# A change to a kernel

A Trainium2 kernel in Tile for eight cores. Each change is traced through the code before it is run; then its result is given, and at the end why.

## The inputs

From the reference program:

~~~python
D_MODEL = 1024
BATCH = 1
SEQ = 512
DEPTH = 1
PLE_DIM = 256
N_HEADS = 8
HEAD_DIM = 64
N_KV_HEADS = 2
HEADS_PER_GROUP = N_HEADS // N_KV_HEADS
L_CMP = 32
D_STRIDE = 16
CMP_HIDDEN = 256
L_SLC = 64
N_SEL = 16
WINDOW = 512
Q_BLOCK = 128
N_BUCKETS = 32
MAX_EXACT = N_BUCKETS // 2
MAX_DISTANCE = 128
D_CONV = D_MODEL // 2
CONV_WIDTH = 31
D_FF = 2816
FFN_CONV_WIDTH = 3
EPS = 1e-6
NEG = -1e30
FORCE = 1e4
N_CONV_IN = 2 * D_CONV
N_Q = N_HEADS * HEAD_DIM
N_KV = 6 * N_KV_HEADS * HEAD_DIM
N_NSA_GATE = 3 * N_HEADS
N_MERGE = 2 * D_MODEL
N_IN = N_CONV_IN + N_Q + N_KV + N_NSA_GATE + N_MERGE
kernel_name = "hybrid_conformer_nsa_gated_block"
_first_inputs = setup_float32
_narrow_inputs = setup_float32
~~~

The reference program's inputs, by name, type and shape, before any split over the cores:

~~~text
x: bfloat16 [1, 512, 1024]
p: bfloat16 [1, 1, 512, 256]
rel_bias: bfloat16 [32, 8]
norm_mix: bfloat16 [1, 1024]
w_in: bfloat16 [1, 1024, 4376]
conv_dw_w: bfloat16 [1, 31, 512]
conv_dw_b: bfloat16 [1, 512]
conv_ln_g: bfloat16 [1, 512]
conv_ln_b: bfloat16 [1, 512]
w_conv_out: bfloat16 [1, 512, 1024]
cmp_pe_k: bfloat16 [1, 32, 64]
cmp_pe_v: bfloat16 [1, 32, 64]
w_ck1: bfloat16 [1, 2048, 256]
w_ck2: bfloat16 [1, 256, 64]
w_cv1: bfloat16 [1, 2048, 256]
w_cv2: bfloat16 [1, 256, 64]
w_attn_out: bfloat16 [1, 512, 1024]
w_out: bfloat16 [1, 1024, 1024]
norm_ffn: bfloat16 [1, 1024]
w_up: bfloat16 [1, 1024, 5632]
ffn_dw_w: bfloat16 [1, 3, 5632]
ffn_dw_b: bfloat16 [1, 5632]
w_down: bfloat16 [1, 2816, 1024]
norm_ple: bfloat16 [1, 1024]
w_ple_gate: bfloat16 [1, 1024, 1024]
w_ple: bfloat16 [1, 256, 1024]
norm_final: bfloat16 [1024]
~~~

## The kernel

This version passes the check below. Parts that the changes do not touch are left out, as marked.

~~~python
import numpy as np
import ml_dtypes
from concourse import mybir
import concourse.bass as bass
BF = mybir.dt.bfloat16
F32 = mybir.dt.float32
FR = mybir.dt.float32r
ALU = mybir.AluOpType
ACTF = mybir.ActivationFunctionType
AX = mybir.AxisListType
GROUPS = [list(range(8))]
W8 = ("core_a", "core_b", "hbm")
W4 = ("core_b", "hbm")
EPS = 1e-6
def input_shard_spec():
    return {
        "p": (None, None, W8, None),
        "rel_bias": (None, W8),
        "conv_dw_w": (None, None, W8),
        "conv_dw_b": (None, W8),
        "conv_ln_g": (None, W8),
        "conv_ln_b": (None, W8),
        "w_ck1": (None, None, W4),
        "w_cv1": (None, None, W4),
        "w_ck2": (None, W4, None),
        "w_cv2": (None, W4, None),
        "w_down": (None, W8, None),
    }
def _bias_onehot():
# ... lines 30 to 39 left out
    oh[32, dist < 0] = 1.0
    return oh
def kernel(tc, ins, outs):
    nc = tc.nc
    out = outs[0]
    x = ins["x"]
    bf = ml_dtypes.bfloat16
    pp_ = np.arange(128)
# ... lines 48 to 55 left out
    MULT, ADD, SUB, MAX, POW = ALU.mult, ALU.add, ALU.subtract, ALU.max, ALU.pow
    V, A, P, T, S = nc.vector, nc.scalar, nc.gpsimd, nc.tensor, nc.sync
    def stt(out, in0, s, in1, op0, op1, eng=None, **kw):
        return (eng or V).scalar_tensor_tensor(out=out, in0=in0, scalar=s, in1=in1, op0=op0, op1=op1, **kw)
    def ts(out, in0, s1, s2=None, op0=MULT, op1=None, eng=None):
        if s2 is None:
            return (eng or V).tensor_scalar(out=out, in0=in0, scalar1=s1, scalar2=None, op0=op0)
        else:
            return (eng or V).tensor_scalar(out=out, in0=in0, scalar1=s1, scalar2=s2, op0=op0, op1=op1)
    def tt(out, in0, in1, op, eng=None):
        return (eng or V).tensor_tensor(out=out, in0=in0, in1=in1, op=op)
    with tc.sbuf_pool(name="sb", bufs=1) as pool, \
            tc.tile_pool(name="ps", bufs=1, space=bass.MemoryType.PSUM) as psp, \
            tc.tile_pool(name="dr", bufs=1, space=bass.MemoryType.DRAM) as drp:
        def sb(shape, dt, name, tag=None):
            return pool.tile(shape, dt, name=name, tag=tag or name)
        def pg(shape, dt, name):
            return psp.tile(shape, dt, name=name, tag="g", bufs=7)
        wps = psp.tile([128, 512], F32, name="wps", tag="w", bufs=1)
        def warm(lhs, rhs, n):
            for _ in range(n):
                T.matmul(wps[0:lhs.shape[1], 0:rhs.shape[1]], lhs, rhs, start=True, stop=True)
        def gate(dma, inst):
            tc.add_manual_dep(dma.ins, inst.ins.name, mybir.DependencyInfo(mybir.DependencyClass.Sync, mybir.DependencyReason.DATA), reason="pace bulk loads")
        def send(sem, dst, src, pattern):
            kw = {"repeat": pattern} if "S" not in pattern.split("->")[0] else {"rearrange": pattern}
            n = cc.remote_dma_broadcast_einops(dst, src, remote_sem=cc.sems[sem], **kw)
            cc.wait_inc(cc.sems[sem], n, acquire=[dst])
        AG, A2A = "R p f -> S p R f", "R p S f -> S p R f"
        mats = sb([128, 448], BF, "mats")
        eye = mats[:, 0:128]
# ... lines 87 to 99 left out
        wz = sb([128, 512], BF, "wz")
        V.memset(wz[:], 0.0)
        V.memset(relc[:], -1e30)
        A.dma_start(out=mats[:], in_=c_mat[:, :])
        A.dma_start(out=st1[:], in_=ins["norm_mix"][0].rearrange("(k p) -> k p", p=128))
# ... lines 105 to 107 left out
        S.dma_start(out=relc[0:32, :], in_=ins["rel_bias"][:, :])
        S.dma_start(out=hot[:], in_=c_hot[:, :])
# ... lines 110 to 112 left out
        pid = nc.partition_id()
# ... lines 114 to 118 left out
        def zt(shape, dt, name, tag=None):
            return zp.tile(shape, dt, name=name, tag=tag or name)
# ... lines 121 to 135 left out
        wc2 = zt([64, 2, 64], FR, "wc2")
# ... lines 137 to 140 left out
        S.dma_start(out=r_q[:, :, 0:64], in_=wi[:, :, bass.ds(pid * 64 + 1024, 64)])
        S.dma_start(out=r_q[:, :, 64:68], in_=wi[:, :, bass.ds(pid * 3 + 2304, 4)])
# ... lines 143 to 146 left out
        P.dma_start(out=st2[0:31, :], in_=ins["conv_dw_w"][0])
        P.dma_start(out=st2[31:32, :], in_=ins["conv_dw_b"][:, :])
        P.dma_start(out=st2[32:33, :], in_=ins["conv_ln_g"][:, :])
        P.dma_start(out=st2[33:34, :], in_=ins["conv_ln_b"][:, :])
        P.dma_start(out=brow[:], in_=ins["conv_dw_b"][:, :])
        P.dma_start(out=st3[:, 0, :], in_=ins["cmp_pe_k"][0])
        P.dma_start(out=st3[:, 1, :], in_=ins["cmp_pe_v"][0])
        xo = sb([128, 512], BF, "xo")
        pr = sb([64, 256], BF, "pr")
        wca = sb([128, 8, 1024], BF, "wca")
# ... lines 157 to 163 left out
        mhalf = sb([128, 4], F32, "mhalf")
        A2 = sb([128, 544], BF, "A2")
        rowv = sb([1, 1040], BF, "rowv")
        scr = drp.tile([1, 1040], BF, name="scr")
        tb = sb([128, 912], BF, "tb")
        gcol = sb([128, 8], F32, "gcol")
        ss = sb([128, 4], F32, "ss")
        junk = sb([128, 1024], BF, "junk", tag="shA")
        junk2 = sb([128, 1024], BF, "junk2", tag="shB")
        rst = sb([128, 4], F32, "rst")
        rsth = sb([128, 4], F32, "rsth")
        dg = sb([128, 4, 128], FR, "dg")
        eye4 = sb([4, 4], FR, "eye4")
        RB = sb([128, 512], F32, "RB")
        pe = sb([128, 32], F32, "pe")
        cw = sb([128, 34], F32, "cw")
        wv = sb([128, 16], BF, "wv")
        lng = sb([128, 2], F32, "lng")
        D = sb([128, 16, 64], BF, "D")
        kk = sb([128, 512], FR, "kk")
        qq = sb([128, 512], FR, "qq")
        za = sb([128, 512], FR, "za")
        vT = sb([128, 512], BF, "vT")
        vv = sb([128, 4, 128], BF, "vv")
        gT = sb([4, 512], FR, "gT")
        gt = sb([128, 4, 4], F32, "gt")
        hx = sb([64, 2, 32], F32, "hx")
        h2 = sb([64, 2, 32], F32, "h2")
        hg = sb([64, 2, 32], FR, "hg")
        ck = sb([64, 96], FR, "ck")
        cka = sb([64, 8, 96], FR, "cka")
        stl = sb([128, 8], F32, "stl")
        sta = sb([128, 8, 8], F32, "sta")
        gid_e = sb([64, 2, 64], FR, "gid_e")
        kc = sb([64, 32], FR, "kc")
        vc = sb([32, 64], BF, "vc")
        cm = sb([128, 4], F32, "cm")
        csum = sb([128, 4], F32, "csum")
        Pc = sb([128, 4, 32], BF, "Pc")
        rc = sb([128, 4], F32, "rc")
        cmask = sb([128, 1], F32, "cmask")
        PcT = sb([32, 4, 128], BF, "PcT")
        mga = sb([128, 8, 2, 64], BF, "mga")
        sred = sb([128, 8], F32, "sred")
        lv = sb([128, 4], F32, "lv")
        nmu = sb([128, 4], F32, "nmu")
        cn = sb([128, 4, 64], BF, "cn")
        ao = sb([128, 512], BF, "ao")
        aoa = sb([128, 8, 64], BF, "aoa")
        PR = [sb([128, 2, 128 * i + 128], BF, "PR%d" % i) for i in range(4)]
        PTs = [sb([128, 2, 128 * i + 128], BF, "PTs%d" % i) for i in range(4)]
        nm = sb([128, 4, 2], F32, "nm")
        sm = sb([128, 4, 2], F32, "sm")
        rs = sb([128, 4, 2], F32, "rs")
        dgs = sb([128, 4, 3, 128], BF, "dgs")
        foldr = sb([128, 128], FR, "foldr")
        hall = [sb([128, 8, 256], BF, "hall%d" % q) for q in range(2)]
        dr_ = [sb([128, 8, 256], BF, "dr%d" % q) for q in range(2)]
        fall = [sb([128, 8, 256], BF, "fall%d" % q) for q in range(2)]
        cc_cm = tc.collective(replica_groups=GROUPS, shared_outs=[t[:] for t in [cka, sta, aoa, mga] + hall + dr_ + fall], sems=11)
        cc = cc_cm.__enter__()
        V.memset(onesf[:], 1.0)
        V.memset(onesb[:], 1.0)
        V.memset(mhalf[:], -0.5)
        V.memset(wv[:], 0.0)
        V.memset(blk[:, :, 31:32].bitcast(F32), 0.0)
        V.memset(ck[:].bitcast(F32), 0.0)
        V.memset(st4[:, 352:384], 0.0)
        V.memset(cmask[:], 1.0)
        V.memset(A2[:], 0.0)
        V.tensor_copy(ones[:], onesf[:])
        V.tensor_copy(foldr[:], mats[:, 192:320])
        V.tensor_copy(eye4[:], eye[0:4, 0:4])
        P.affine_select(out=cmask[:], in_=cmask[:], compare_op=ALU.is_ge, fill=0.0, base=-31, pattern=[[0, 1]], channel_multiplier=1)
        def sq(i, eng):
            if eng is A:
                A.activation(junk[:], xr[:, i, :], ACTF.Square, accum_out=ss[:, i:i + 1])
            else:
                stt(junk2[:], xr[:, i, :], 1.0, xr[:, i, :], MULT, MULT, accum_out=ss[:, i:i + 1])
        sq(0, A)
        pt = pg([128, 8], BF, "ptg")
        T.transpose(pt[:], st1[:], eye[0:8, 0:8])
        V.tensor_copy(gcol[:], pt[:])
        def xt(h, k2):
            pt = pg([128, 2, 256], BF, "ptx")
            for j in range(2):
                for i in range(2):
                    T.transpose(pt[:, j, 128 * i:128 * i + 128], xr[:, 2 * h + i, 128 * (2 * k2 + j):128 * (2 * k2 + j) + 128], eye)
            for j in range(2):
                k = 2 * k2 + j
                if j == 0:
                    ts(xT[:, k, 256 * h:256 * h + 256], pt[:, j], gcol[:, k:k + 1])
                else:
                    A.activation(xT[:, k, 256 * h:256 * h + 256], pt[:, j], ACTF.Copy, scale=gcol[:, k:k + 1])
        for k2 in range(4):
            xt(0, k2)
        pbs = []
        for o, n in ((0, 512), (512, 512), (1024, 16)):
            ps = pg([1, 512], F32, "pbias")
            T.matmul(ps[:, 0:n], relc[:], hot[:, o:o + n], start=True, stop=True)
            pbs.append((ps, o, n))
        for b_, (ps, o, n) in enumerate(pbs):
            (A.copy if b_ != 1 else V.tensor_copy)(rowv[:, o:o + n], ps[:, 0:n])
        P.tensor_copy(w_kk[:, 0:4], r_kk[:, 0:4])
        P.dma_start(out=scr[:, :], in_=rowv[:])
# ... lines 269 to 279 left out
        P.dma_start(out=tb[:], in_=bass.AP(sf.tensor, sf.offset, [[1, 128], [1, 912]]))
        for j in range(2):
            S.dma_start(out=r_v[:, :, j, :], in_=wi[:, :, bass.ds(o64 + (1920 + 256 * j), 64)])
        S.dma_start(out=r_c1[0:64, :, :], in_=ins["w_ck1"][0].rearrange("(l d) h -> d l h", d=64))
        S.dma_start(out=r_c1[64:128, :, :], in_=ins["w_cv1"][0].rearrange("(l d) h -> d l h", d=64))
        S.dma_start(out=r_c2[:, 0, :], in_=ins["w_ck2"][0])
        S.dma_start(out=r_c2[:, 1, :], in_=ins["w_cv2"][0])
        S.dma_start(out=gmt[:], in_=c_gm[bass.ds(pid, 1), :].broadcast_to([128, 2]))
        P.tensor_copy(w_u[:], r_u[:])
        def zmm(wk, name, m=128):
            ps = pg([128, 512], F32, name)
            for k in range(8):
                T.matmul(ps[0:m, :], wk(k), xT[:, k, :], start=k == 0, stop=k == 7)
            return ps
        def fl(w):
            return lambda k: w[:, k].rearrange("p j c -> p (j c)")
# ... lines 296 to 313 left out
        for k in range(8):
# ... lines 315 to 317 left out
            T.matmul(zza[:], fl(w_a)(k), xT[:, k, :], start=k == 0, stop=k == 7)
        ts(rsth[:], rst[:], 0.5)
        A.copy(gT[:], zq[64:68, :])
        A.copy(RB[:], prb[:])
        def bulk(g, out, in_):
            gate(S.dma_start(out=out, in_=in_), g)
        def ld_out(g, q):
            bulk(g, out=wout[:, 2 * q:2 * q + 2, :], in_=ins["w_out"][0].rearrange("(k p) c -> p k c", p=128)[:, 2 * q:2 * q + 2, :])
        bulk(g_q, out=r_m[:], in_=wi[:, :, bass.ds(pid * 256 + 2328, 256)])
        for b_, nm_ in ((0, "w_conv_out"), (64, "w_attn_out")):
            for q in range(4):
                bulk(g_w, out=wca[b_:b_ + 64, 2 * q:2 * q + 2, :], in_=ins[nm_][0].rearrange("(r p) c -> p r c", p=64)[:, 2 * q:2 * q + 2, :])
        P.tensor_copy(w_v[:], r_v[:])
        P.tensor_copy(wc1[:, 0:16], r_c1[:, 0:16])
        tt(kk[:], zkk[:], RB[:], MULT)
        stt(qq[0:64, :], zq[0:64, :], 0.125, RB[0:64, :], MULT, MULT)
        A.copy(qq[64:128, :], qq[0:64, :])
        A.copy(wc1[:, 16:32], r_c1[:, 16:32])
        zzu = zmm(fl(w_u), "zu")
        tt(za[:], zza[:], RB[:], MULT)
        zav = za[:].rearrange("p (c l) -> p c l", l=16)
        for q in range(2):
            tt(blk[:, 16 * q:16 * q + 16, 0:31], zav[:, q:q + 31, :].rearrange("p c l -> p l c"),
               pe[:, 16 * q:16 * q + 16].unsqueeze(2).to_broadcast([128, 16, 31]), ADD)
        P.tensor_copy(wc2[:], r_c2[:])
        tt(D[:], eye2.unsqueeze(1).to_broadcast([128, 16, 64]), wv[:].unsqueeze(2).to_broadcast([128, 16, 64]), MULT, eng=P)
        sps = {}
        def scores(i):
            n = 128 * (i + 1)
            sp = [pg([128, 512], F32, "sps%d" % b) for b in range(2)]
            sps[i] = sp
            for b in range(2):
                T.matmul(sp[b][:, 0:n], qq[64 * b:64 * b + 64, 128 * i:128 * i + 128], kk[64 * b:64 * b + 64, 0:n], start=True, stop=False)
            for b in range(2):
                g = T.matmul(sp[b][:, 0:n], rev, tb[:, 384 - 128 * i:384 - 128 * i + n], start=False, stop=True)
            return g
        def softmax(i):
            n = 128 * (i + 1)
            for b in range(2):
                V.tensor_reduce(out=nm[:, i, b:b + 1], in_=sps[i][b][:, 0:n], axis=AX.X, op=MAX, negate=True)
                A.activation(PR[i][:, b, 0:n], sps[i][b][:, 0:n], ACTF.Exp, bias=nm[:, i, b:b + 1], accum_out=sm[:, i, b:b + 1])
        def scales(i):
            V.reciprocal(rs[:, i, :], sm[:, i, :])
            tt(rs[:, i, :], rs[:, i, :], gt[:, i, 1:3], MULT)
            for b in range(2):
                ts(dgs[:, i, b, :], eye, rs[:, i, b:b + 1])
        def transp(i):
            n = 128 * (i + 1)
            pts = PTs[i]
            if i < 2:
                ps = pg([128, 2, n], F32, "pPT")
                for b in range(2):
                    for j in range(i + 1):
                        T.matmul(ps[:, b, 128 * j:128 * j + 128], PR[i][:, b, 128 * j:128 * j + 128], dgs[:, i, b, :], start=True, stop=True)
                A.copy(pts[:], ps[:])
                return
            for b in range(2):
                ps = pg([128, 512], F32, "pPT")
                for j in range(i + 1):
                    T.matmul(ps[:, 128 * j:128 * j + 128], PR[i][:, b, 128 * j:128 * j + 128], dgs[:, i, b, :], start=True, stop=True)
                (V.tensor_copy if b == 0 else A.copy)(pts[:, b, 0:n], ps[:, 0:n])
        def values(i):
            for b in range(2):
                for j in range(i + 1):
                    T.matmul(po[i // 2][64:128, i % 2, :], vv[:, j, 64 * b:64 * b + 64], PTs[i][:, b, 128 * j:128 * j + 128], start=i % 2 == 0 and b == 0 and j == 0, stop=False)
        def zmerge(j, ps, k0, k1):
            for k in range(k0, k1):
                T.matmul(ps[:], w_m[:, k, 128 * j:128 * j + 128], xT[:, k, :], start=k == 0, stop=k == 7)
        def mergegate(j, ps):
            tmp = sb([128, 512], F32, "mtmp%d" % j, tag="sh" + "CD"[j])
            tt(tmp[:], ps[:], RB[:], MULT)
            A.activation(mgt[:, :, j, :], tmp[:].rearrange("p (s f) -> p s f", s=8), ACTF.Tanh, scale=0.5)
            send(3 + j, mga[:, :, j, :], mgt[:, :, j, :], A2A)
        ph = []
        def hidden(l0, l1):
            for l in range(l0, l1):
                for j in range(2):
                    T.matmul(ph[j][:], wc1[64 * j:64 * j + 64, l, :], blk[64 * j:64 * j + 64, l, :], start=l == 0, stop=l == 31)
        zzv = None
        def vproj(k0, k1):
            for k in range(k0, k1):
                T.matmul(zzv[:], fl(w_v)(k), xT[:, k, :], start=k == 0, stop=k == 7)
        uz = sb([128, 512], F32, "uz", tag="shA")
        tu = sb([64, 512], F32, "tu", tag="shB")
        scores(0)
        pgt = pg([128, 4, 4], F32, "pgt")
        for i in range(4):
            T.matmul(pgt[:, i, :], gT[:, 128 * i:128 * i + 128], eye4[:], start=True, stop=True)
        tt(uz[:], zzu[:], RB[:], MULT)
        A.activation(tu[:], uz[64:128, :], ACTF.Tanh, scale=0.5)
        softmax(0)
        stt(A2[0:64, 32:544], tu[:], 1.0, uz[0:64, :], ADD, MULT)
        P.tensor_copy(A2[64:128, 33:544], A2[0:64, 32:543])
        P.tensor_copy(w_m[:, :, 0:128], r_m[:, :, 0:128])
        for i in range(4):
            A.activation(gt[:, i, :], pgt[:, i, :], ACTF.Tanh, scale=rsth[:, i:i + 1])
        ts(gt[:], gt[:], 0.5, 0.5, MULT, ADD)
        scales(0)
        zzv = pg([128, 512], F32, "zzv")
        ph.extend(pg([64, 32], F32, "ph%d" % j) for j in range(2))
        vproj(0, 2)
        hidden(0, 16)
        vproj(2, 6)
        hidden(16, 32)
        vproj(6, 8)
        for j in range(2):
            V.tensor_copy(hx[:, j, :], ph[j][:])
        tt(h2[:], hx[:], hx[:], MULT)
        ts(h2[:], h2[:], 0.044715, 1.0, MULT, ADD)
        tt(h2[:], h2[:], hx[:], MULT)
        A.activation(h2[:], h2[:], ACTF.Tanh, scale=0.7978845608028654)
        stt(hg[:], h2[:], 1.0, hx[:], ADD, MULT)
        for j in range(2):
            ts(gid_e[:, j, :], eye[0:64, 0:64], gmt[0:64, j:j + 1], eng=P)
        P.tensor_copy(w_m[:, :, 128:256], r_m[:, :, 128:256])
        A.copy(vT[:], zzv[:])
        scores(1)
        softmax(1)
        scores(2)
        pk = pg([64, 96], F32, "pk")
        T.matmul(pk[:, 0:32], wc2[:, 0, :], hg[:, 0, :], start=True, stop=True)
        g_pk = T.matmul(pk[0:32, 32:96], hg[:, 1, :], wc2[:, 1, :], start=True, stop=True)
        A.copy(ck[:, 0:32], pk[:, 0:32])
        A.copy(ck[0:32, 32:96], pk[0:32, 32:96])
        send(0, cka[:], ck[:], AG)
        for h in range(2):
            bulk(g_w, out=xo[64 * h:64 * h + 64, :], in_=x[0, bass.ds(pid * 64, 64), 512 * h:512 * h + 512])
        bulk(g_w, out=pr[:], in_=ins["p"][0, 0])
        ld_out(g_pk, 0)
        softmax(2)
        pcv = pg([128, 4, 64], F32, "pcv")
        def conv(i):
            T.matmul(pcv[:, i, :], onesb[:], brow[:], start=True, stop=False)
            for m in range(16):
                T.matmul(pcv[:, i, :], A2[:, 2 + 2 * m + 128 * i:2 + 2 * m + 128 * i + 128], D[:, m, :], start=False, stop=m == 15)
        for i in range(4):
            conv(i)
        scales(1)
        pvt = pg([128, 4, 128], BF, "pvt")
        for i in range(4):
            T.transpose(pvt[:, i, :], vT[:, 128 * i:128 * i + 128], eye)
        sqt = sb([128, 4, 64], F32, "sqt", tag="shC")
        V.tensor_reduce(out=stl[:, 0:4], in_=pcv[:], axis=AX.X, op=ADD)
        A.activation(sqt[:], pcv[:], ACTF.Square)
        V.tensor_reduce(out=stl[:, 4:8], in_=sqt[:], axis=AX.X, op=ADD)
        send(1, sta[:], stl[:], AG)
        transp(0)
        transp(1)
        for i in range(4):
            A.activation(vv[:, i, :], pvt[:, i, :], ACTF.Copy, scale=rst[:, i:i + 1])
        scales(2)
        pk2 = pg([64, 96], F32, "pk2")
        for r in range(8):
            T.matmul(pk2[:], gid_e[:, r // 4, :], cka[:, r, :], start=r == 0, stop=r == 7)
        A.copy(kc[:], pk2[:, 0:32])
        A.copy(vc[:], pk2[0:32, 32:96])
        g_s3 = scores(3)
        for q in range(1, 4):
            ld_out(g_s3, q)
        for nm_, t in (("norm_ffn", gf), ("norm_ple", gp), ("norm_final", gl)):
            src = ins[nm_]
            for h in range(2):
                v = src[0:1, 512 * h:512 * h + 512] if nm_ != "norm_final" else src[512 * h:512 * h + 512].unsqueeze(0)
                bulk(g_s3, out=t[64 * h:64 * h + 64, :], in_=v.broadcast_to([64, 512]))
        for gv in range(2):
            bulk(g_s3, out=st4[3 * gv:3 * gv + 3, 0:352], in_=ins["ffn_dw_w"][0][:, bass.ds(pid * 352 + 2816 * gv, 352)])
            bulk(g_s3, out=st4[6 + gv:7 + gv, 0:352], in_=ins["ffn_dw_b"][:, bass.ds(pid * 352 + 2816 * gv, 352)])
        wpl = sb([128, 2, 1024], BF, "wpl", tag="xr")
        bulk(g_s3, out=wpl[:], in_=ins["w_ple"][0].rearrange("(k p) c -> p k c", p=128))
        softmax(3)
        pcb = pg([128, 4, 32], F32, "pcb")
        for i in range(4):
            T.matmul(pcb[:, i, :], qq[0:64, 128 * i:128 * i + 128], kc[:], start=True, stop=False)
            T.matmul(pcb[:, i, :], rev, tb[:, 415 - 128 * i:415 - 128 * i + 497:16], start=False, stop=True)
        V.tensor_reduce(out=cm[:], in_=pcb[:], axis=AX.X, op=MAX, negate=True)
        for i in range(4):
            A.activation(Pc[:, i, :], pcb[:, i, :], ACTF.Exp, bias=cm[:, i:i + 1], accum_out=csum[:, i:i + 1])
        V.tensor_reduce(out=sred[:], in_=sta[:].rearrange("p r f -> p f r"), axis=AX.X, op=ADD)
        ts(sred[:], sred[:], 1.0 / 512)
        tt(lv[:], sred[:, 0:4], sred[:, 0:4], MULT)
        stt(lv[:], sred[:, 4:8], EPS, lv[:], ADD, SUB)
        tt(lv[:], lv[:], mhalf[:], POW, eng=P)
        transp(2)
        mgt = sb([128, 8, 2, 64], BF, "mgt", tag="hot")
        po = [pg([128, 2, 128], F32, "po%d" % j) for j in range(2)]
        values(0)
        values(1)
        zm0 = pg([128, 512], F32, "zm0")
        zmerge(0, zm0, 0, 8)
        stt(nmu[:], sred[:, 0:4], -1.0, lv[:], MULT, MULT)
        for i in range(4):
            ts(cn[:, i, :], pcv[:, i, :], lv[:, i:i + 1], nmu[:, i:i + 1], MULT, ADD)
        V.reciprocal(rc[:], csum[:])
        tt(rc[:], rc[:], gt[:, :, 0], MULT)
        tt(rc[:, 0:1], rc[:, 0:1], cmask[:], MULT)
        for i in range(4):
            ts(dgs[:, i, 2, :], eye, rc[:, i:i + 1])
        scales(3)
        values(2)
        pcn = [pg([64, 2, 128], BF, "pcn%d" % j) for j in range(2)]
        for i in range(4):
            T.transpose(pcn[i // 2][:, i % 2, :], cn[:, i, :], eye)
        ppc = [pg([32, 2, 128], F32, "pPc%d" % j) for j in range(2)]
        for i in range(4):
            T.matmul(ppc[i // 2][:, i % 2, :], Pc[:, i, :], dgs[:, i, 2, :], start=True, stop=True)
        V.tensor_copy(PcT[:, 0:2], ppc[0][:])
        A.copy(PcT[:, 2:4], ppc[1][:])
        transp(3)
        mergegate(0, zm0)
        zm1 = pg([128, 512], F32, "zm1")
        zmerge(1, zm1, 0, 8)
        ld = sb([64, 2, 256], F32, "ld", tag="shA")
        th = sb([64, 2, 256], F32, "th", tag="shB")
        for h in range(2):
            A.activation(th[:, h], pcn[h][:].rearrange("p i r -> p (i r)"), ACTF.Tanh, scale=lng[0:64, 0:1], bias=lng[0:64, 1:2])
            ts(ld[:, 1 - h], pcn[1 - h][:].rearrange("p i r -> p (i r)"), lng[0:64, 0:1], lng[0:64, 1:2], MULT, ADD)
        for h in range(2):
            stt(ao[0:64, 256 * h:256 * h + 256], th[:, h], 1.0, ld[:, h], ADD, MULT)
        for i in range(2):
            T.matmul(po[0][64:128, i, :], vc[:], PcT[:, i, :], start=False, stop=i == 1)
        V.tensor_copy(ao[64:128, 0:256], po[0][64:128].rearrange("p i r -> p (i r)"))
        values(3)
        for i in range(2, 4):
            T.matmul(po[1][64:128, i - 2, :], vc[:], PcT[:, i, :], start=False, stop=i == 3)
        A.copy(ao[64:128, 256:512], po[1][64:128].rearrange("p i r -> p (i r)"))
        send(2, aoa[:], ao[:].rearrange("p (s f) -> p s f", s=8), A2A)
        mergegate(1, zm1)
        y0 = sb([128, 8, 64], F32, "y0", tag="shC")
        y1 = sb([128, 8, 64], F32, "y1", tag="shD")
        yT = sb([128, 8, 64], BF, "yT")
        ya, yc = [], []
        for h in range(2):
            yc.append(pg([128, 4, 64], F32, "yc"))
            ya.append(pg([128, 4, 64], F32, "ya"))
            for d in range(4):
                for r in range(8):
                    for b_, ps in ((0, yc[h]), (64, ya[h])):
                        T.matmul(ps[:, d, :], wca[b_:b_ + 64, r, 512 * h + 128 * d:512 * h + 128 * d + 128], aoa[b_:b_ + 64, r, :], start=r == 0, stop=r == 7)
        for h in range(2):
            d = slice(4 * h, 4 * h + 4)
            stt(y1[:, d], mga[:, 2 * h:2 * h + 2].rearrange("p r j f -> p (r j) f"), 1.0, yc[h][:], ADD, MULT)
            stt(y0[:, d], mga[:, 4 + 2 * h:6 + 2 * h].rearrange("p r j f -> p (r j) f"), 1.0, ya[h][:], ADD, MULT)
            g_up = tt(yT[:, d], y1[:, d], y0[:, d], ADD)
        def rowmm(lhs, w, nk, name, kmap=lambda k: k):
            ps = pg([128, 512], F32, name)
            for k in range(nk):
                for h in range(2):
                    T.matmul(ps[64 * h:64 * h + 64, :], lhs[:, k, :], w[:, kmap(k), 512 * h:512 * h + 512], start=k == 0, stop=k == nk - 1)
            return ps
        x1 = sb([128, 512], F32, "x1")
        px = [pg([128, 256], F32, "px1") for _ in range(2)]
        for n in range(2):
            for k in range(8):
                for h in range(2):
                    T.matmul(px[n][64 * h:64 * h + 64, :], yT[:, k, :], wout[:, k, 512 * h + 256 * n:512 * h + 256 * n + 256], start=k == 0, stop=k == 7)
        zp_cm.__exit__(None, None, None)
        with tc.sbuf_pool(name="fp", bufs=1, reuse_waits="tile") as fp:
            def ft(shape, dt, name, tag=None):
                return fp.tile(shape, dt, name=name, tag=tag or name)
            wup = ft([128, 8, 704], BF, "wup")
            for q in range(2):
                for gv in range(2):
                    gate(S.dma_start(out=wup[:, 4 * q:4 * q + 4, 352 * gv:352 * gv + 352],
                                     in_=ins["w_up"][0].rearrange("(k p) c -> p k c", p=128)[:, 4 * q:4 * q + 4, bass.ds(pid * 352 + 2816 * gv, 352)]), g_up)
            wdn = ft([128, 3, 1024], BF, "wdn")
            wpg = ft([128, 8, 1024], BF, "wpg")
            jk = ft([128, 512], F32, "jk")
            def rstd(xt, name):
                s2 = ft([128, 2], FR, name + "s")
                with nc.allow_low_precision(reason="sums of squares feed a float32r matmul"):
                    for h in range(2):
                        A.activation(jk[:, 256 * h:256 * h + 256], xt[:, 256 * h:256 * h + 256], ACTF.Square, accum_out=s2[:, h:h + 1])
                return rfin(s2, name)
            def rfin(s2, name):
                ps = pg([128, 1], F32, name + "p")
                for h in range(2):
                    T.matmul(ps[:], foldr[:], s2[:, h:h + 1], start=h == 0, stop=h == 1)
                rr = ft([128, 1], F32, name + "r")
                ts(rr[:], ps[:], EPS, op0=ADD)
                tt(rr[:], rr[:], mhalf[:, 0:1], POW, eng=P)
                return rr
            def normT(xt, g, name):
                xg = ft([128, 512], FR, name + "g", tag="xg")
                rr = rstd(xt, name)
                tt(xg[:], xt[:], g[:], MULT)
                dr = ft([128, 128], FR, name + "d", tag="ndg")
                ts(dr[:], eye, rr[:])
                outs_ = []
                for q in range(2):
                    ps = pg([128, 256], F32, name + "t")
                    for j in range(2):
                        T.matmul(ps[:, 128 * j:128 * j + 128], xg[:, 256 * q + 128 * j:256 * q + 128 * j + 128], dr[:], start=True, stop=True)
                    o = ft([128, 4, 64], BF, name + "o%d" % q)
                    if q == 0:
                        V.tensor_copy(o[:].rearrange("p k r -> p (k r)"), ps[:])
                    else:
                        A.copy(o[:].rearrange("p k r -> p (k r)"), ps[:])
                    outs_.append(o)
                return outs_
            kmap = [0, 4, 1, 5, 2, 6, 3, 7]
            for h in range(2):
                c = slice(256 * h, 256 * h + 256)
                stt(x1[:, c], px[h][:], 0.5, xo[:, c], MULT, ADD)
            warm(yT[:, 0:2].rearrange("p d r -> p (d r)"), yT[:, 0:4].rearrange("p d r -> p (d r)"), 4)
            hT = normT(x1, gf, "n1")
# ... lines 623 to 642 left out
            res = {}
            def upmm(ps, t, gv, q):
                m = 128 if t < 2 else 96
                for k in range(4):
                    T.matmul(ps[0:m, :], wup[:, kmap[4 * q + k], 352 * gv + 128 * t:352 * gv + 128 * t + m], hav[q][:, :, k, :], start=q == 0 and k == 0, stop=q == 1 and k == 3)
            def upevac(ps, t, gv):
                m = 128 if t < 2 else 96
                ac = ft([128, 512], F32, "ac%d%d" % (t, gv), tag="ac%d" % ((2 * t + gv) % 4))
                ev = A.activation(ac[0:m], ps[0:m], ACTF.Identity, bias=fw[0:m, t, 6 + gv:7 + gv], scale=fw[0:m, t, 3 * gv + 2:3 * gv + 3])
                stt(ac[0:m, 1:512], ps[0:m, 0:511], fw[0:m, t, 3 * gv + 1:3 * gv + 2], ac[0:m, 1:512], MULT, ADD)
                stt(ac[0:m, 2:512], ps[0:m, 0:510], fw[0:m, t, 3 * gv:3 * gv + 1], ac[0:m, 2:512], MULT, ADD)
                res[t, gv] = ac
                return ev
            def upact(t):
                m = 128 if t < 2 else 96
                A.activation(res[t, 0][0:m], res[t, 0][0:m], ACTF.Gelu_apprx_tanh)
                tt(act[0:m, t, :], res[t, 0][0:m], res[t, 1][0:m], MULT)
# ... lines 660 to 680 left out
            def dn01(q, u):
                pdt = pg([128, 2, 256], F32, "pdn")
                pd[q, u] = pdt
                for t in range(2):
                    for j in range(2):
                        s = 2 * u + j
                        for h in range(2):
                            T.matmul(pdt[64 * h:64 * h + 64, j, :], act[:, t, 64 * s:64 * s + 64], wdn[:, t, 512 * h + 256 * q:512 * h + 256 * q + 256],
                                     start=t == 0 and j == 0, stop=False)
            def dn2(q, u):
                for j in range(2):
                    s = 2 * u + j
                    for h in range(2):
                        T.matmul(pd[q, u][64 * h:64 * h + 64, j, :], act[0:96, 2, 64 * s:64 * s + 64], wdn[0:96, 2, 512 * h + 256 * q:512 * h + 256 * q + 256],
                                 start=False, stop=j == 1)
                (V.tensor_copy if u % 2 == 0 else A.copy)(ds_[q][:, 2 * u:2 * u + 2, :], pd[q, u][:])
# ... lines 697 to 711 left out
            def gatemm(q):
                for k in range(4 * q, 4 * q + 4):
                    for h in range(2):
                        T.matmul(pgl[64 * h:64 * h + 64, :], xnT[q][:, k % 4, :], wpg[:, kmap[k], 512 * h:512 * h + 512], start=k == 0, stop=k == 7)
            warm(ds_[1][:, 0, 0:128], ds_[1][:, 0, :], 8)
            for q in range(2):
                c = slice(256 * q, 256 * q + 256)
                px2 = pg([128, 256], F32, "px2")
                for r in range(8):
                    T.matmul(px2[:], eye, dr_[q][:, r, :], start=r == 0, stop=r == 7)
                if q == 1:
                    gatemm(0)
                tt(x2[:, c], px2[:], x1[:, c], ADD)
                with nc.allow_low_precision(reason="sums of squares feed a float32r matmul"):
                    A.activation(jk[:, c], x2[:, c], ACTF.Square, accum_out=s2[:, q:q + 1])
                tt(xg2[:, c], x2[:, c], gp[:, c], MULT)
                ps = pg([128, 256], BF, "ptn")
                for j in range(2):
                    T.transpose(ps[:, 128 * j:128 * j + 128], xg2[:, 256 * q + 128 * j:256 * q + 128 * j + 128], eye)
                xnT[q] = ft([128, 4, 64], BF, "xnT%d" % q)
                V.tensor_copy(xnT[q][:].rearrange("p k r -> p (k r)"), ps[:])
            rr2 = rfin(s2, "n2")
            gatemm(1)
            rh2 = ft([128, 1], F32, "rh2")
            ts(rh2[:], rr2[:], 0.5)
            tg = ft([128, 512], F32, "tg", tag="ac0")
            x3 = ft([128, 512], F32, "x3", tag="ac1")
            for h in range(2):
                c = slice(256 * h, 256 * h + 256)
                A.activation(tg[:, c], pgl[:, c], ACTF.Tanh, scale=rh2[:])
                stt(x3[:, c], tg[:, c], 1.0, ppl[:, c], ADD, MULT)
                tt(x3[:, c], x3[:, c], x2[:, c], ADD)
            rr = rstd(x3, "n3")
            xgl = ft([128, 512], F32, "xgl", tag="ac2")
            tt(xgl[:], x3[:], gl[:], MULT)
            fin = [ft([128, 256], BF, "fin%d" % q) for q in range(2)]
            for q in range(2):
                ts(fin[q][:], xgl[:, 256 * q:256 * q + 256], rr[:])
            for q in range(2):
                send(9 + q, fall[q][:], fin[q][:], AG)
            for q in range(2):
                for h in range(2):
                    o = 512 * h + 256 * q
                    (S if h == 0 else A).dma_start(out=out[0, :, o:o + 256].rearrange("(R r) c -> r R c", r=64), in_=fall[q][64 * h:64 * h + 64])
        cc_cm.__exit__(None, None, None)
        order.__exit__(None, None, None)
~~~

## The check

Each version is built for the chip and then run in the instruction-level simulator with its race detector on. The run must end, and the outputs must be finite and agree with the reference within bounds. A version can fail by a data race, a semaphore race, a deadlock, NaN or inf, wrong values, a read of memory that it has not written, or a refusal by the build. The simulator fills memory that was never written with NaN and refuses most reads of bytes that still belong to an earlier tile. Tile gives a tile its slot at its first write; tiles of one tag take their slots in the order in which the code first writes them, while other ready work may be reordered; a deadlock over slots is found when the kernel is built.

## Change 1, to the kernel above

~~~diff
--- before.py
+++ after.py
@@ -2,6 +2,7 @@
 import ml_dtypes
 from concourse import mybir
 import concourse.bass as bass
+from concourse.libnrt import PhysicalAddress, get_dma_mask_from_physical, logical_to_physical_core_id
 BF = mybir.dt.bfloat16
 F32 = mybir.dt.float32
 FR = mybir.dt.float32r
@@ -199,14 +200,15 @@
         vc = sb([32, 64], BF, "vc")
         cm = sb([128, 4], F32, "cm")
         csum = sb([128, 4], F32, "csum")
-        Pc = sb([128, 4, 32], BF, "Pc")
+        Pc = sb([128, 4, 32], F32, "Pc")
+        PcS = sb([128, 4, 32], BF, "PcS")
         rc = sb([128, 4], F32, "rc")
         cmask = sb([128, 1], F32, "cmask")
         PcT = sb([32, 4, 128], BF, "PcT")
         mga = sb([128, 8, 2, 64], BF, "mga")
         sred = sb([128, 8], F32, "sred")
         lv = sb([128, 4], F32, "lv")
-        nmu = sb([128, 4], F32, "nmu")
+        c1 = sb([128, 4, 64], F32, "c1")
         cn = sb([128, 4, 64], BF, "cn")
         ao = sb([128, 512], BF, "ao")
         aoa = sb([128, 8, 64], BF, "aoa")
@@ -215,7 +217,7 @@
         nm = sb([128, 4, 2], F32, "nm")
         sm = sb([128, 4, 2], F32, "sm")
         rs = sb([128, 4, 2], F32, "rs")
-        dgs = sb([128, 4, 3, 128], BF, "dgs")
+        dgs = sb([128, 4, 2, 128], BF, "dgs")
         foldr = sb([128, 128], FR, "foldr")
         hall = [sb([128, 8, 256], BF, "hall%d" % q) for q in range(2)]
         dr_ = [sb([128, 8, 256], BF, "dr%d" % q) for q in range(2)]
@@ -356,11 +358,11 @@
             for b in range(2):
                 V.tensor_reduce(out=nm[:, i, b:b + 1], in_=sps[i][b][:, 0:n], axis=AX.X, op=MAX, negate=True)
                 A.activation(PR[i][:, b, 0:n], sps[i][b][:, 0:n], ACTF.Exp, bias=nm[:, i, b:b + 1], accum_out=sm[:, i, b:b + 1])
-        def scales(i):
+        def scales(i, eng=None):
             V.reciprocal(rs[:, i, :], sm[:, i, :])
             tt(rs[:, i, :], rs[:, i, :], gt[:, i, 1:3], MULT)
             for b in range(2):
-                ts(dgs[:, i, b, :], eye, rs[:, i, b:b + 1])
+                ts(dgs[:, i, b, :], eye, rs[:, i, b:b + 1], eng=eng)
         def transp(i):
             n = 128 * (i + 1)
             pts = PTs[i]
@@ -412,14 +414,14 @@
         for i in range(4):
             A.activation(gt[:, i, :], pgt[:, i, :], ACTF.Tanh, scale=rsth[:, i:i + 1])
         ts(gt[:], gt[:], 0.5, 0.5, MULT, ADD)
+        tt(gt[:, 0, 0:1], gt[:, 0, 0:1], cmask[:], MULT)
         scales(0)
         zzv = pg([128, 512], F32, "zzv")
         ph.extend(pg([64, 32], F32, "ph%d" % j) for j in range(2))
+        hidden(0, 16)
         vproj(0, 2)
-        hidden(0, 16)
-        vproj(2, 6)
         hidden(16, 32)
-        vproj(6, 8)
+        vproj(2, 8)
         for j in range(2):
             V.tensor_copy(hx[:, j, :], ph[j][:])
         tt(h2[:], hx[:], hx[:], MULT)
@@ -431,27 +433,28 @@
             ts(gid_e[:, j, :], eye[0:64, 0:64], gmt[0:64, j:j + 1], eng=P)
         P.tensor_copy(w_m[:, :, 128:256], r_m[:, :, 128:256])
         A.copy(vT[:], zzv[:])
-        scores(1)
-        softmax(1)
-        scores(2)
         pk = pg([64, 96], F32, "pk")
         T.matmul(pk[:, 0:32], wc2[:, 0, :], hg[:, 0, :], start=True, stop=True)
-        g_pk = T.matmul(pk[0:32, 32:96], hg[:, 1, :], wc2[:, 1, :], start=True, stop=True)
+        T.matmul(pk[0:32, 32:96], hg[:, 1, :], wc2[:, 1, :], start=True, stop=True)
         A.copy(ck[:, 0:32], pk[:, 0:32])
         A.copy(ck[0:32, 32:96], pk[0:32, 32:96])
         send(0, cka[:], ck[:], AG)
         for h in range(2):
             bulk(g_w, out=xo[64 * h:64 * h + 64, :], in_=x[0, bass.ds(pid * 64, 64), 512 * h:512 * h + 512])
         bulk(g_w, out=pr[:], in_=ins["p"][0, 0])
-        ld_out(g_pk, 0)
+        scores(1)
+        softmax(1)
+        scores(2)
         softmax(2)
         pcv = pg([128, 4, 64], F32, "pcv")
         def conv(i):
             T.matmul(pcv[:, i, :], onesb[:], brow[:], start=True, stop=False)
             for m in range(16):
-                T.matmul(pcv[:, i, :], A2[:, 2 + 2 * m + 128 * i:2 + 2 * m + 128 * i + 128], D[:, m, :], start=False, stop=m == 15)
-        for i in range(4):
-            conv(i)
+                g = T.matmul(pcv[:, i, :], A2[:, 2 + 2 * m + 128 * i:2 + 2 * m + 128 * i + 128], D[:, m, :], start=False, stop=m == 15)
+            return g
+        for i in range(4):
+            g_cv = conv(i)
+        ld_out(g_cv, 0)
         scales(1)
         pvt = pg([128, 4, 128], BF, "pvt")
         for i in range(4):
@@ -463,14 +466,14 @@
         send(1, sta[:], stl[:], AG)
         transp(0)
         transp(1)
-        for i in range(4):
-            A.activation(vv[:, i, :], pvt[:, i, :], ACTF.Copy, scale=rst[:, i:i + 1])
         scales(2)
         pk2 = pg([64, 96], F32, "pk2")
         for r in range(8):
             T.matmul(pk2[:], gid_e[:, r // 4, :], cka[:, r, :], start=r == 0, stop=r == 7)
         A.copy(kc[:], pk2[:, 0:32])
         A.copy(vc[:], pk2[0:32, 32:96])
+        for i in range(4):
+            A.activation(vv[:, i, :], pvt[:, i, :], ACTF.Copy, scale=rst[:, i:i + 1])
         g_s3 = scores(3)
         for q in range(1, 4):
             ld_out(g_s3, q)
@@ -485,54 +488,51 @@
         wpl = sb([128, 2, 1024], BF, "wpl", tag="xr")
         bulk(g_s3, out=wpl[:], in_=ins["w_ple"][0].rearrange("(k p) c -> p k c", p=128))
         softmax(3)
+        transp(2)
         pcb = pg([128, 4, 32], F32, "pcb")
         for i in range(4):
             T.matmul(pcb[:, i, :], qq[0:64, 128 * i:128 * i + 128], kc[:], start=True, stop=False)
             T.matmul(pcb[:, i, :], rev, tb[:, 415 - 128 * i:415 - 128 * i + 497:16], start=False, stop=True)
-        V.tensor_reduce(out=cm[:], in_=pcb[:], axis=AX.X, op=MAX, negate=True)
-        for i in range(4):
-            A.activation(Pc[:, i, :], pcb[:, i, :], ACTF.Exp, bias=cm[:, i:i + 1], accum_out=csum[:, i:i + 1])
         V.tensor_reduce(out=sred[:], in_=sta[:].rearrange("p r f -> p f r"), axis=AX.X, op=ADD)
         ts(sred[:], sred[:], 1.0 / 512)
         tt(lv[:], sred[:, 0:4], sred[:, 0:4], MULT)
         stt(lv[:], sred[:, 4:8], EPS, lv[:], ADD, SUB)
         tt(lv[:], lv[:], mhalf[:], POW, eng=P)
-        transp(2)
+        V.tensor_reduce(out=cm[:], in_=pcb[:], axis=AX.X, op=MAX, negate=True)
+        for i in range(4):
+            A.activation(Pc[:, i, :], pcb[:, i, :], ACTF.Exp, bias=cm[:, i:i + 1], accum_out=csum[:, i:i + 1])
+        tt(c1[:], pcv[:], sred[:, 0:4].unsqueeze(2).to_broadcast([128, 4, 64]), SUB)
         mgt = sb([128, 8, 2, 64], BF, "mgt", tag="hot")
         po = [pg([128, 2, 128], F32, "po%d" % j) for j in range(2)]
         values(0)
         values(1)
         zm0 = pg([128, 512], F32, "zm0")
         zmerge(0, zm0, 0, 8)
-        stt(nmu[:], sred[:, 0:4], -1.0, lv[:], MULT, MULT)
-        for i in range(4):
-            ts(cn[:, i, :], pcv[:, i, :], lv[:, i:i + 1], nmu[:, i:i + 1], MULT, ADD)
+        scales(3, P)
         V.reciprocal(rc[:], csum[:])
         tt(rc[:], rc[:], gt[:, :, 0], MULT)
-        tt(rc[:, 0:1], rc[:, 0:1], cmask[:], MULT)
-        for i in range(4):
-            ts(dgs[:, i, 2, :], eye, rc[:, i:i + 1])
-        scales(3)
+        tt(PcS[:], Pc[:], rc[:].unsqueeze(2).to_broadcast([128, 4, 32]), MULT)
+        tt(cn[:], c1[:], lv[:].unsqueeze(2).to_broadcast([128, 4, 64]), MULT)
         values(2)
-        pcn = [pg([64, 2, 128], BF, "pcn%d" % j) for j in range(2)]
-        for i in range(4):
-            T.transpose(pcn[i // 2][:, i % 2, :], cn[:, i, :], eye)
-        ppc = [pg([32, 2, 128], F32, "pPc%d" % j) for j in range(2)]
-        for i in range(4):
-            T.matmul(ppc[i // 2][:, i % 2, :], Pc[:, i, :], dgs[:, i, 2, :], start=True, stop=True)
+        ppc = [pg([32, 2, 128], BF, "pPc%d" % j) for j in range(2)]
+        for i in range(4):
+            T.transpose(ppc[i // 2][:, i % 2, :], PcS[:, i, :], eye)
+        pcn = pg([128, 2, 128], BF, "pcn")
+        for j in range(2):
+            T.transpose(pcn[:, j, :], cn[:, 2 * j:2 * j + 2, :].rearrange("p i c -> p (i c)"), eye)
         V.tensor_copy(PcT[:, 0:2], ppc[0][:])
         A.copy(PcT[:, 2:4], ppc[1][:])
+        ld = sb([128, 256], F32, "ld", tag="shA")
+        th = sb([128, 256], F32, "th", tag="shB")
+        A.activation(th[:], pcn[:].rearrange("p i r -> p (i r)"), ACTF.Tanh, scale=lng[:, 0:1], bias=lng[:, 1:2])
+        ts(ld[:], pcn[:].rearrange("p i r -> p (i r)"), lng[:, 0:1], lng[:, 1:2], MULT, ADD)
+        mergegate(0, zm0)
         transp(3)
-        mergegate(0, zm0)
         zm1 = pg([128, 512], F32, "zm1")
         zmerge(1, zm1, 0, 8)
-        ld = sb([64, 2, 256], F32, "ld", tag="shA")
-        th = sb([64, 2, 256], F32, "th", tag="shB")
-        for h in range(2):
-            A.activation(th[:, h], pcn[h][:].rearrange("p i r -> p (i r)"), ACTF.Tanh, scale=lng[0:64, 0:1], bias=lng[0:64, 1:2])
-            ts(ld[:, 1 - h], pcn[1 - h][:].rearrange("p i r -> p (i r)"), lng[0:64, 0:1], lng[0:64, 1:2], MULT, ADD)
-        for h in range(2):
-            stt(ao[0:64, 256 * h:256 * h + 256], th[:, h], 1.0, ld[:, h], ADD, MULT)
+        aov = ao[0:64].rearrange("p (j i r) -> p i j r", j=2, i=2)
+        for i in range(2):
+            stt(aov[:, i], th[64 * i:64 * i + 64].rearrange("p (j r) -> p j r", j=2), 1.0, ld[64 * i:64 * i + 64].rearrange("p (j r) -> p j r", j=2), ADD, MULT)
         for i in range(2):
             T.matmul(po[0][64:128, i, :], vc[:], PcT[:, i, :], start=False, stop=i == 1)
         V.tensor_copy(ao[64:128, 0:256], po[0][64:128].rearrange("p i r -> p (i r)"))
@@ -747,8 +747,18 @@
             fin = [ft([128, 256], BF, "fin%d" % q) for q in range(2)]
             for q in range(2):
                 ts(fin[q][:], xgl[:, 256 * q:256 * q + 256], rr[:])
-            for q in range(2):
-                send(9 + q, fall[q][:], fin[q][:], AG)
+            for arm in tc.SwitchCoreId([mybir.EngineType.Pool], n=128):
+                r = arm.logical % 8
+                root = logical_to_physical_core_id(arm.logical - r)
+                pa = PhysicalAddress.from_phys(root, node_id=0)
+                assert pa.rid == arm.pa.rid
+                mask = get_dma_mask_from_physical(arm.pa.phys, root)
+                for q in range(2):
+                    cc.remote_dma(fall[q][:, r, :], fin[q][:], remote_sem=cc.sems[9 + q], pid=pa.pnc, routing_id=pa.rid, dma_engine_mask=mask)
+                if r == 0:
+                    for q in range(2):
+                        total = sum(bin(get_dma_mask_from_physical(logical_to_physical_core_id(arm.logical + j), root)).count("1") for j in range(8))
+                        cc.wait_inc(cc.sems[9 + q], total, acquire=[fall[q][:]])
             for q in range(2):
                 for h in range(2):
                     o = 512 * h + 256 * q
~~~

### Trace

1. Inventory, in diff order.
 - Import of three address helpers.
 - `Pc` becomes F32, `PcS` (BF) is new, `nmu` becomes `c1` [128,4,64] F32, and `dgs` loses its third plane.
 - `scales` takes an engine.
 - `cmask` is multiplied into `gt[:, 0, 0:1]` early.
 - `hidden` and `vproj` are reordered. `pk` and send 0 move ahead of `scores(1)`. `ld_out(..., 0)` is gated on `g_cv`.
 - The `vv` copies move behind `pk2`, and `transp(2)` moves ahead of `pcb`.
 - LayerNorm becomes a subtract then a multiply. `PcS` is transposed. `pcn` becomes one [128,2,128] tile. `ld` and `th` become [128,256] in tags shA and shB.
 - The last all-gather on `sems[9+q]` becomes `remote_dma` calls under `SwitchCoreId`.

2. Are the removed names still used? `nmu` was read only by the removed `cn` loop. Plane 2 of `dgs` was read only by the removed `ppc` matmuls; `transp` reads planes 0 and 1. `g_pk` was used only by `ld_out(g_pk, 0)`, now `ld_out(g_cv, 0)`, and `conv` returns `g` from m = 15. Every name resolves.
 SBUF growth per partition: `Pc` +256, `PcS` +256, `c1` 1024 less `nmu` 16, `dgs` −1024. That is about +0.5 KiB, which is small; the total cannot be formed from the printed lines.

3. Does the early mask give the same gate? `tt(gt[:, 0, 0:1], gt[:, 0, 0:1], cmask[:], MULT)` follows the affine `ts(gt[:], ...)`. Column 0 of the gate is read only by `tt(rc[:], rc[:], gt[:, :, 0], MULT)`. Chunk 0 therefore gets `gate*mask/csum`, as the old `rc[:, 0:1]` product did. `cmask` was written by the memset and `P.affine_select` long before. Equal.

4. Do the compressed probabilities keep shape and type? `Pc[:, i, :]` is F32 from Exp. `PcS` is `Pc` times `rc` broadcast over 32, both [128,4,32] in SBUF. `T.transpose(ppc[i // 2][:, i % 2, :], PcS[:, i, :], eye)` takes bf16 [128,32] to [32,128] in a bf16 PSUM tile. Runs of 128 elements are even in length and start on 4-byte boundaries, so the paired two-byte writes the Trainium skill's PSUM page describes for transposes land at their own addresses. `PcT[:, 0:2]` and `[:, 2:4]` get both halves. The old identity-diagonal product gave the same values up to rounding.

5. LayerNorm: c1 = pcv − mean, with `sred[:, 0:4]` already scaled by 1/512; cn = c1·lv, where lv is (E[x²]+eps−mean²) to the power −0.5. This equals the old `pcv*lv + nmu`. `c1` has one PSUM tensor input, `pcv`, and one SBUF input, which Vector may take. `cn` reads two SBUF operands.
 The transposes take `cn[:, 2*j:2*j+2, :]` as [128,128], so partition 64i+c of `pcn[:, j]` is channel c of chunk 2j+i. With "(j i r)", `aov[:, i]` at j addresses column 256j+128i+r: chunk 0 (j=0, i=0) at 0, chunk 1 at 128, chunk 3 at 384. Correct. For i=1 the `stt` reads `th[64:128]` and `ld[64:128]`, the same start quadrant.

6. Question: are `lng[64:128]` ever written? The old reads stopped at partition 64, and the writer of `lng` is in left-out lines. The tile is declared `lng = sb([128, 2], ...)`. Not settled on the page, and no fault is taken from it.

7. Does the 7-slot tag "g" still drain? First-write order: sps0 ×2, pgt, zzv, ph ×2, pk, sps1 ×2, sps2 ×2, pcv, pvt, pPT0, pPT1, pk2, sps3 ×2, pPT2 ×2, pcb, po ×2, zm0, ppc ×2, pcn, pPT3 ×2, zm1.
 - At `pk`, `ph` are released by the `hx` copies and `zzv` by `A.copy(vT...)`, neither of which needs `pk`.
 - From `pcv` to the second pPT2, the softmaxes free each `sps` pair and copies free the pPT tiles, so few are live.
 - At `pcn` the live set is po0, po1, zm0, ppc0, ppc1, pcn, because `pcb` is finished by Exp and `pcv` by `c1`: six tiles. `transp(3)` follows `mergegate(0, zm0)` and the `ppc` and `pcn` evacuations.
 No cycle appears.
 Moving `hidden(0, 16)` ahead of `vproj(0, 2)` changes only interleaving; `ph0`, `ph1` and `zzv` have separate tiles, so starts do not clear one another.

8. `scales(3, P)` puts `dgs` writes on GpSimd with `eye`, `rs` and `dgs` all in SBUF, which that engine may use. `transp(3)` reads them later, and Tile orders the pair. `vv` is written before its first reader, `values(0)`; `kc` and `vc` are still written before `pcb` and the `vc` matmuls. Legal.

9. The tail. Old: `send(9 + q, fall[q][:], fin[q][:], AG)` filled all eight `[:, R, :]` slices on every core, and each core waited through `cc.wait_inc`.
 New: `r = arm.logical % 8`, `root = logical_to_physical_core_id(arm.logical - r)`.
 - Core 0: r=0, destination its own `fall[q][:, 0, :]`.
 - Core 3: r=3, destination core 0's `fall[q][:, 3, :]`.
 - Core 7: slice 7 on core 0.
 So core 0 receives all eight slices. It waits for `total`, the sum of mask bits over j = 0..7, on a separate semaphore per q. If each engine in a mask gives one increment, only the complete set meets the wait; the `remote_dma` contract is not printed, so this count rests on the expression.

10. Question: what do cores 1 to 7 hold in `fall`? No arm sends to them, since every destination is `root`. They do not enter `if r == 0`, so no wait or acquire runs there either. `fall` is declared once and has no memset. No other printed line writes it.

11. Do those cores read it? The loop `(S if h == 0 else A).dma_start(out=out[0, :, o:o + 256]..., in_=fall[q][64 * h:64 * h + 64])` stands after the switch, outside any arm. On core 3, q=0, h=0 it reads `fall[0][0:64]`, all eight R, into columns 0 to 255 of `out`; q=1, h=1 covers 768 to 1023. All of that core's `out` comes from never-written bytes, which the simulator fills with NaN. Only core 0 gets a finite result. Nothing on the page restricts the check to core 0's output, although such a restriction would make this version coherent.

12. Weighing. The attention and convolution rewrites agree by hand, and slots drain. The tail leaves seven of eight cores copying unwritten `fall` to `out`, certain on every schedule. It comes first as NaN in an output; a refused unwritten read is the alternative wording. The doubt is whether the check examines only core 0, in which case the version would likely pass, with `lng[64:128]` as the other unseen point. The forecast is NaN in the outputs of the non-root cores.

Verdict before the run: it produces NaN or inf (chance of passing: 42 in 100).

### Result

The version read memory that it had not written, or went out of bounds.

~~~text
concourse.bass_interp.WorkerFailure: Worker process crashed during simulation: 2 (exit code 1), 3 (exit code 1), 4 (exit code 1), 5 (exit code 1), 6 (exit code 1), 7 (exit code 1), 8 (exit code 1)
Worker 2 raised RuntimeError: Attempt to read data for sbuf tensor fall0_257 (id: 111) accessed memory that's uninitialized
(The other workers' errors are in this exception's `raised`, and on stderr.)
~~~

## Trying a fix

Steps 10 and 11 found it: fall0_257 is `fall[0]`, and workers 2 to 8, likely cores 1 to 7, read it for `out` though only `root` is sent slices. The repair restores all-core delivery, since nothing printed confines the output check to core 0.

~~~diff
--- before.py
+++ after.py
@@ -748,16 +748,6 @@
             for q in range(2):
                 ts(fin[q][:], xgl[:, 256 * q:256 * q + 256], rr[:])
-            for arm in tc.SwitchCoreId([mybir.EngineType.Pool], n=128):
-                r = arm.logical % 8
-                root = logical_to_physical_core_id(arm.logical - r)
-                pa = PhysicalAddress.from_phys(root, node_id=0)
-                assert pa.rid == arm.pa.rid
-                mask = get_dma_mask_from_physical(arm.pa.phys, root)
-                for q in range(2):
-                    cc.remote_dma(fall[q][:, r, :], fin[q][:], remote_sem=cc.sems[9 + q], pid=pa.pnc, routing_id=pa.rid, dma_engine_mask=mask)
-                if r == 0:
-                    for q in range(2):
-                        total = sum(bin(get_dma_mask_from_physical(logical_to_physical_core_id(arm.logical + j), root)).count("1") for j in range(8))
-                        cc.wait_inc(cc.sems[9 + q], total, acquire=[fall[q][:]])
+            for q in range(2):
+                send(9 + q, fall[q][:], fin[q][:], AG)
             for q in range(2):
                 for h in range(2):
~~~

Each core again receives all eight slices of both `fall` tiles, and `acquire=[dst]` makes its output DMAs wait for them. This tail passed in the kernel before the change. The build and every read before the tail got through, so slots and `lng` look sound. What remains is a value error or race in the kept attention and LayerNorm rewrites that the crash hid; the hand trace shows neither, so a pass is likely. Chance of passing: 93 in 100.

The patched version was refused by the build.

~~~text
(Matmult: I-1053)Source Kernel "test_kernel:timed_kernel"File "kernel.py",line 594 [INTERNAL_ERROR] [NCC_IXCG864] ISA check failed - Please open a support ticket at https:/issues/new. You may also be able to obtain more information using the 'XLA_IR_DEBUG' and 'XLA_HLO_DEBUG' environment variables.
~~~

### A second try, on top of the first

The unwritten read no longer shows; another fault does. Counting from `values(3)`, line 539 after the hunk `+488,51`, puts line 594 at `T.matmul(ps[:], foldr[:], s2[:, h:h + 1], ...)` in `rfin`. It is the only printed float32r product with one moving column. The message names no failed rule. Change 1 leaves the call alone, but `Pc`, `PcS`, `c1` and `dgs` together grow by 496 bytes before `foldr` is declared, so a float32r operand rule that depends on placement is the likely cause, not a proven one. The repair tried here takes this product off the float32r form. Viewing both operands as `F32`, as `ck[:].bitcast(F32)` already does, keeps the rewrites and all three uses of `rfin`.

~~~diff
--- before.py
+++ after.py
@@ -592,5 +592,5 @@
                 ps = pg([128, 1], F32, name + "p")
                 for h in range(2):
-                    T.matmul(ps[:], foldr[:], s2[:, h:h + 1], start=h == 0, stop=h == 1)
+                    T.matmul(ps[:], foldr[:].bitcast(F32), s2[:, h:h + 1].bitcast(F32), start=h == 0, stop=h == 1)
                 rr = ft([128, 1], F32, name + "r")
                 ts(rr[:], ps[:], EPS, op0=ADD)
~~~

The product becomes plain float32 over the same bytes, shape and accumulation group, so a float32r restriction cannot refuse it, and the sums lose no precision. No tile or slot is added. The risk is that the unnamed rule concerns an address or field that float32 shares, or that a later float32r matmul, such as the one in `normT`, breaks it too. The cause rests on inference, so the odds are moderate. Chance of passing: 66 in 100.

The patched version passed the check.

The run confirms that no core reads unwritten bytes of its two `fall` tiles and that the build takes the float32 product; no chip ran it. Try 1 cures the read by giving up the root-only gather; keeping the stores to the root core would be another way. Its forecast "What remains is a value error or race" was false: the build refused that patched version. Try 2's placement cause remains a guess, and its 496 bytes count the removed `nmu`.

## Why change 1 failed

The rule that bytes must be written before a read is the simulator's, from the message. Before the change `send(9 + q, fall[q][:], fin[q][:], AG)` protected the stores: it filled all eight slices on every core and acquired them there. Under the change the join pads the other arms' counts, so seven cores' stores do not hang but copy what nothing wrote. On a chip they would likely copy stale SBUF into their `out`; the printed code does not settle whether that matters (not run).

The second fault is a refusal by the build's ISA check. The float32r product of `foldr` with one column of `s2` was refused, and viewing both operands as float32 sufficed. Which rule it broke is not printed. The same call passed before change 1, so the dtype and the single column alone do not explain the refusal; an effect of where the tiles lie remains unproven. Change 1's own version reached the simulator with the same call and the same tile declarations, and the check builds before it runs, so it is not shown that change 1 alone brings the refusal about. The float32 view is a way around a rule that is not known.

The trace in hindsight. Steps 9 to 11 decided the first fault, and that cause is the real one. No step foresaw the build's refusal of a matmul that the change did not edit.

Step 12 is false in "It comes first as NaN in an output": the read itself was refused, which step 12 kept only as the alternative. It is also false in "in which case the version would likely pass": the unwritten read on the other seven cores is refused whichever core's `out` is compared. Whether every core's `out` is compared stays open.

Step 7 is false in "zzv, ph ×2": `hidden(0, 16)` now precedes `vproj(0, 2)`, so the two `ph` tiles are first written before `zzv`. It is also false in "po ×2, zm0": `po[1]` is first written by `values(2)`, after `zmerge(0, zm0, 0, 8)`. Its conclusion about slots is unaffected. Step 10's "no wait or acquire runs there either" misses that the stores after the join wait on every core for the largest count over the arms.

Step 6 is settled by the pass of the patched version, which still reads `lng[64:128]`: an unwritten read would have been refused. Step 9's count of mask bits is not tested by the patched version, which has no `remote_dma`.

To carry over. When an all-gather is replaced by sends to one root core, check that every later read of the gathered buffer runs only on cores where its bytes are written, including output stores left after the per-core switch. That one version reached the simulator does not show that the build accepts a patched version of it.
